# A change to a kernel

A Trainium2 kernel in Tile. Each change is traced through the code before it is run; then its result is given, and at the end why.

## The inputs

From the reference program:

~~~python
D_MODEL = 1024
BATCH = 1
SEQ = 1024
DEPTH = 2
N_MIXERS = 2
N_ATTN_LAYERS = (DEPTH + 1) // 2
N_POOL_LAYERS = DEPTH // 2
GRID_W = 64
EPS = 1e-6
HEAD_DIM = 64
N_HEADS = D_MODEL // HEAD_DIM
N_KV_HEADS = 4
GQA_GROUP = N_HEADS // N_KV_HEADS
Q_BLOCK = 128
ROPE_THETA = 10000.0
ROPE_PAIRS = HEAD_DIM // 4
QKV_DIM = (N_HEADS + 2 * N_KV_HEADS) * HEAD_DIM
POOL_WINDOWS = (2, 4, 8, 16)
N_POOL_GROUPS = len(POOL_WINDOWS)
POOL_GROUP_W = D_MODEL // N_POOL_GROUPS
MEM_LEN = 256
X_HEADS = 4
X_HEAD_DIM = D_MODEL // X_HEADS
D_FF = 2816
CONV_W = 3
kernel_name = "hybrid_axial_gqa_pool_encoder"
_drawn_inputs = setup_inputs
def setup_inputs(seed: int = 0) -> dict:
    key = jax.random.key(seed)
    ks = jax.random.split(key, 24)
    f32 = jnp.float32
    def nrm(k, shape, scale):
        return jax.random.normal(k, shape, f32) * scale
    def gain(k, shape):
        return 1.0 + 0.05 * jax.random.normal(k, shape, f32)
    na, nb = N_ATTN_LAYERS, N_POOL_LAYERS
    return {
        "x": nrm(ks[0], (BATCH, SEQ, D_MODEL), 1.0),
        "mem": nrm(ks[1], (BATCH, MEM_LEN, D_MODEL), 1.0),
        "attn_norm": gain(ks[2], (na, D_MODEL)),
        "attn_w_qkv": nrm(ks[3], (na, D_MODEL, QKV_DIM), D_MODEL ** -0.5),
        "attn_q_gain": gain(ks[4], (na, HEAD_DIM)),
        "attn_k_gain": gain(ks[5], (na, HEAD_DIM)),
        "attn_w_o": nrm(ks[6], (na, N_HEADS * HEAD_DIM, D_MODEL), (N_HEADS * HEAD_DIM) ** -0.5),
        "pool_norm": gain(ks[7], (nb, D_MODEL)),
        "pool_w": nrm(ks[8], (nb, N_POOL_GROUPS, POOL_GROUP_W, POOL_GROUP_W), POOL_GROUP_W ** -0.5),
        "pool_scale": gain(ks[9], (nb, D_MODEL)),
        "xattn_norm": gain(ks[10], (DEPTH, D_MODEL)),
        "mem_norm": gain(ks[11], (DEPTH, D_MODEL)),
        "xattn_w_q": nrm(ks[12], (DEPTH, D_MODEL, D_MODEL), D_MODEL ** -0.5),
        "xattn_w_kv": nrm(ks[13], (DEPTH, D_MODEL, 2 * D_MODEL), D_MODEL ** -0.5),
        "xattn_w_o": nrm(ks[14], (DEPTH, D_MODEL, D_MODEL), D_MODEL ** -0.5),
        "ffn_norm": gain(ks[15], (DEPTH, D_MODEL)),
        "ffn_w_up": nrm(ks[16], (DEPTH, D_MODEL, 2 * D_FF), D_MODEL ** -0.5),
        "ffn_conv_w": nrm(ks[17], (DEPTH, CONV_W, 2 * D_FF), CONV_W ** -0.5),
        "ffn_conv_b": nrm(ks[18], (DEPTH, 2 * D_FF), 0.02),
        "ffn_w_down": nrm(ks[19], (DEPTH, D_FF, D_MODEL), D_FF ** -0.5),
        "final_norm": gain(ks[20], (D_MODEL,)),
    }
def setup_inputs(seed=0):
    import zlib
    import numpy as np
    out = dict(_drawn_inputs(seed))
    spreads = {}
    factors = {'attn_norm': 8.0,
     'attn_q_gain': 8.0,
     'attn_k_gain': 8.0,
     'xattn_norm': 7.677,
     'mem_norm': 5.33,
     'ffn_conv_b': 9.59,
     'pool_norm': 3.791,
     'pool_scale': 3.934,
     'ffn_norm': 3.691}
    for name, (base, spread) in spreads.items():
        noise = np.random.default_rng([zlib.crc32(name.encode()), seed]).standard_normal(out[name].shape)
        drawn = base * np.exp(spread * noise) if base else spread * noise
        out[name] = __import__('jax').numpy.asarray(drawn.astype(out[name].dtype))
    for name, factor in factors.items():
        out[name] = (out[name] * factor).astype(out[name].dtype)
    return out
~~~

## The kernel

This version passes the check below. Parts that the changes do not touch are left out, as marked.

~~~python
from contextlib import ExitStack
from functools import partial
import numpy as np
import concourse.bass as bass
import concourse.tile as tile
from concourse import mybir
from concourse.masks import make_identity
F32 = mybir.dt.float32
F32R = mybir.dt.float32r
AF = mybir.ActivationFunctionType
OP = mybir.AluOpType
AX = mybir.AxisListType
P = 128
D = 1024
S = 1024
NT = S // P
NK = D // P
GRID_W = 64
EPS = 1e-6
HD = 64
NH = 16
NKV = 4
ROPE_THETA = 10000.0
ROPE_PAIRS = HD // 4
WINDOWS = (2, 4, 8, 16)
MEM = 256
XH = 4
XHD = D // XH
FF = 2816
NF = FF // P
PAD = 8
PIECE = P - 2 * PAD
NPIECE = -(-S // PIECE)
LAST = S - (NPIECE - 1) * PIECE
POOL_ORDER = ((0, "rest"), (2, "stage"), (3, "split"), (5, "norm"), (1, "fetch"), (10, "go"), (6, "split2"),
              (4, "stage2"), (12, "go2"), (4, "out"), (1, "scale"), (2, "mix"), (5, "turn"))
TA, E0, ES, EN = 0, 3, 2, 3
N_SLOTS = 20
def rope_tables():
    rows = S // GRID_W
    row = np.repeat(np.arange(rows, dtype=np.float32), GRID_W)
    col = np.tile(np.arange(GRID_W, dtype=np.float32), rows)
    inv = (np.float32(ROPE_THETA) ** (-np.arange(ROPE_PAIRS, dtype=np.float32) / np.float32(ROPE_PAIRS))).astype(np.float32)
    ang = np.stack([row[:, None] * inv, col[:, None] * inv], axis=1).astype(np.float32)
    c, s = np.cos(ang), np.sin(ang)
    cos = np.stack([c, c], axis=2).reshape(S, HD)
    sin = np.stack([-s, s], axis=2).reshape(S, HD)
    return np.ascontiguousarray(np.concatenate([cos, sin], axis=1).astype(np.float32))
def band_table():
    t = np.arange(S)
    parts = []
    for w in WINDOWS:
        lo, hi = np.clip(t - w // 2, 0, S), np.clip(t + w - w // 2, 0, S)
        inside = (t[:, None] >= lo[None, :]) & (t[:, None] < hi[None, :])
        b = inside / (hi - lo)[None, :].astype(np.float64) - np.eye(S)
        first, last = np.zeros((P, PIECE)), np.zeros((P, LAST))
        first[PAD:] = b[:P - PAD, :PIECE]
        last[:LAST + PAD] = b[S - LAST - PAD:, S - LAST:]
        parts += [b[PIECE - PAD:2 * PIECE + PAD, PIECE:2 * PIECE], first, last]
    return np.ascontiguousarray(np.concatenate(parts, axis=1).astype(np.float32))
def skewed(n, *stages):
    for step in range(n + max(lag for lag, _ in stages)):
        for lag, stage in stages:
            if 0 <= step - lag < n:
                stage(step - lag)
class Slots:
    def __init__(self, tiles):
        self.tiles = tiles
        self.freed = {(i, h): 0 for i in range(len(tiles)) for h in range(2)}
        self.clock = 0
    def whole(self):
        return [i for i in range(len(self.tiles)) if (i, 0) in self.freed and (i, 1) in self.freed]
    def get(self):
        i = min(self.whole(), key=lambda i: max(self.freed[i, 0], self.freed[i, 1]))
        del self.freed[i, 0], self.freed[i, 1]
        return i
    def put(self, *slots):
        self.put_half(*((i, h) for i in slots for h in range(2)))
    def get_half(self):
        h = min(self.freed, key=lambda h: (self.freed[h], (h[0], 1 - h[1]) in self.freed))
        del self.freed[h]
        return h
    def put_half(self, *hs):
        self.clock += 1
        for h in hs:
            self.freed[h] = self.clock
    def v(self, i, a):
        return self.tiles[i].rearrange("p (a b) -> p a b", a=a)
    def hv(self, h):
        return self.tiles[h[0]][:, h[1] * 1024:(h[1] + 1) * 1024]
class Seven:
    LO, HI = slice(0, 512), slice(512, 1024)
    def __init__(self, kn, w, columns, X, Xd, gain):
        self.kn, self.nc, self.R = kn, kn.nc, kn.R
        self.w, self.columns, self.X, self.Xd, self.gain = w, columns, X, Xd, gain
        self.H, self.raws, self.ops, self.bank, self.spare, self.ps, self.r = {}, {}, {}, {}, [], {}, {}
    def rows(self, t):
        self.nc.sync.dma_start(out=self.Xd[t * P:(t + 1) * P, :], in_=self.X[t])
        self.r[t] = self.kn.row_rstd(self.X[t])
    def norm(self, t):
        x = self.X[t]
        self.nc.vector.scalar_tensor_tensor(x, x, self.r.pop(t), self.gain, op0=OP.mult, op1=OP.mult)
    def turn(self, t):
        self.ps[t] = [self.kn.psB() for _ in range(2)]
        for b in range(NK):
            self.nc.tensor.transpose(self.ps[t][b // 4][:, b % 4 * P:(b % 4 + 1) * P],
                                     self.X[t][:, b * P:(b + 1) * P], self.kn.ident)
    def parts(self, name, t):
        if name not in self.H:
            self.H[name] = [self.R.get(), self.R.get()]
        return (self.R.v(s, 4)[:, :, t // 2 * P:(t // 2 + 1) * P] for s in self.H[name])
    def keep(self, name, t, src):
        self.kn.hi_lo(*self.parts(name, t), src.rearrange("p (a b) -> p a b", a=4))
    def late(self, name, t):
        lo, hi = self.LO, self.HI
        src = {"T2": self.X[t][:, hi], "T3": self.X[t][:, lo], "T4": self.X[t - 1][:, hi]}[name]
        self.keep(name, t, src)
    def sub(self, e, out, p, q):
        e.tensor_tensor(out=out, in0=p, in1=q, op=OP.subtract)
    def take1(self, t):
        nc, ps, lo, hi = self.nc, self.ps[t], self.LO, self.HI
        x, y = self.X[t - t % 2], self.X[t]
        nc.scalar.copy(y[:, lo], ps[0])
        if t % 2:
            self.sub(nc.vector, x[:, lo], ps[0], x[:, lo])
            self.sub(nc.vector, y[:, hi], ps[1], x[:, lo])
            self.sub(nc.vector, y[:, lo], ps[1], y[:, lo])
    def take2(self, t):
        nc, ps, lo, hi = self.nc, self.ps.pop(t), self.LO, self.HI
        x, y = self.X[t - t % 2], self.X[t]
        if t % 2 == 0:
            nc.scalar.copy(y[:, hi], ps[1])
            self.keep("B11", t, ps[0])
            self.keep("B21", t, ps[1])
        else:
            self.keep("T1", t, x[:, lo])
            self.keep("B22", t, ps[1])
            if t < 4:
                self.fourth(nc.gpsimd, t)
    def fourth(self, e, t):
        x, y, hi = self.X[t - 1], self.X[t], self.HI
        self.sub(e, x[:, hi], x[:, hi], y[:, hi])
    def load(self, f, js=(0, 1)):
        tiles = self.raws.setdefault(f, [])
        more = len(js) if js == (0,) else 4 - len(tiles)
        tiles.extend(self.spare.pop(0) if self.spare else self.kn.scr() for _ in range(more))
        for j in js:
            c = self.columns(f)[j]
            src = self.w[:, c:c + P].rearrange("(k p) n -> p k n", p=P)
            self.nc.sync.dma_start(out=tiles[j].rearrange("p (k n) -> p k n", k=NK), in_=src)
    def blocks(self, f):
        names = (("A11", "A12"), ("A21", "A22"), ("S1", "S2"), ("S3", "S4"))
        return {n: r[:, h * 512:(h + 1) * 512] for r, pair in zip(self.raws[f], names) for h, n in enumerate(pair)}
    def sums(self, f, *which):
        b = self.blocks(f)
        how = {"S1": ("A21", "A22", OP.add), "S2": ("S1", "A11", OP.subtract), "S4": ("A12", "S2", OP.subtract),
               "S3": ("A11", "A21", OP.subtract)}
        for n in which:
            p, q, op = how[n]
            self.nc.vector.tensor_tensor(out=b[n], in0=b[p], in1=b[q], op=op)
    def halves(self, h):
        return self.R.hv(h)[:, :512], self.R.hv(h)[:, 512:]
    def split(self, f, *names):
        for name in names:
            h = self.ops[f, name] = self.R.get_half()
            self.kn.hi_lo(*self.halves(h), self.blocks(f)[name])
    def product(self, f, left, right, out, start):
        R = self.R
        ah, al = (x.rearrange("p (k n) -> p k n", k=4) for x in self.halves(self.ops[f, left]))
        bh, bl = (R.v(s, 4) for s in self.H[right])
        for k in range(4):
            self.kn.mm3(out, ah[:, k], al[:, k], bh[:, k], bl[:, k], start and k == 0, k == 3, not start)
        R.put_half(self.ops.pop((f, left)))
    @staticmethod
    def half(u, h):
        return u.rearrange("p (t h c) -> p h t c", h=2, c=P)[:, h]
    def put(self, u, h, p):
        self.nc.scalar.copy(self.half(u, h), p.rearrange("p (t c) -> p t c", c=P))
    def add(self, u, h, p):
        u = self.half(u, h)
        self.nc.vector.tensor_tensor(out=u, in0=p.rearrange("p (t c) -> p t c", c=P), in1=u, op=OP.add)
    def p2(self, f):
        x = self.kn.psA()[:, :512]
        self.product(f, "A12", "B21", x, True)
        u = self.bank[f] = {"g": self.kn.scr()}
        return lambda: self.put(u["g"], 0, x)
    def p1(self, f):
        u = self.bank[f]
        z = u["z"] = self.kn.psB()
        self.product(f, "A11", "B11", z, True)
        return lambda: self.add(u["g"], 0, z)
    def p5(self, f):
        u = self.bank[f]
        y = u["y"] = self.kn.psB()
        self.product(f, "S1", "T1", y, True)
        u["v"] = self.kn.scr()
        return lambda: self.put(u["v"], 1, y)
    def p6(self, f):
        u = self.bank[f]
        self.product(f, "S2", "T2", u["z"], False)
        return lambda: self.put(u["g"], 1, u["z"])
    def p3(self, f):
        u = self.bank[f]
        self.product(f, "S4", "B22", u["y"], False)
        return lambda: self.add(u["g"], 1, u["y"])
    def p7(self, f):
        u = self.bank[f]
        self.product(f, "S3", "T3", u["z"], False)
        return lambda: self.add(u["v"], 1, u["z"])
    def p4(self, f):
        u = self.bank[f]
        self.product(f, "A22", "T4", u["z"], False)
        return lambda: self.put(u["v"], 0, u["z"])
    def begin(self, gemm, add, free, between, gate):
        late, split = self.late, self.split
# ... lines 216 to 238 left out
        read = {2: self.p2(0), 1: self.p1(0)}
# ... lines 240 to 244 left out
        read[2], read[0], read[5] = self.p2(1), self.p1(1), self.p5(0)
# ... lines 246 to 250 left out
        read[6] = self.p6(0)
# ... lines 252 to 256 left out
        read[3] = self.p3(0)
# ... lines 258 to 266 left out
        read[7] = self.p7(0)
# ... lines 268 to 274 left out
        read[4] = self.p4(0)
        self.sums(1, "S1")
        split(1, "S1")
        read[5] = self.p5(1)
# ... lines 279 to 285 left out
        read[5]()
    def done(self, f):
        self.spare.extend(self.raws.pop(f)[1 if f == 1 else 0:])
class Kernel:
    def __init__(self, ctx, tc, a, out):
        self.ctx, self.tc, self.nc, self.a, self.out = ctx, tc, tc.nc, a, out
        pool = lambda name, **k: ctx.enter_context(tc.tile_pool(name=name, bufs=1, **k))
        self.cst = pool("cst")
        self.rp = pool("rslots")
        self.fp = pool("fp")
        self.st = pool("st")
        self.R = Slots([self.rp.tile([P, 2048], F32R, name=f"R{i}") for i in range(N_SLOTS)])
        nc = self.nc
        self.ident = self.cst.tile([P, P], F32, name="ident")
        make_identity(nc, self.ident)
        self.mh = self.cst.tile([P, 8], F32, name="mh")
        nc.vector.memset(self.mh, -0.5)
    def psA(self):
        return self.ps.tile([P, 1024], F32, name="pA", bufs=self.banks[0])
    def psB(self):
        return self.ps.tile([P, 512], F32, name="pB", bufs=self.banks[1])
    def psum(self, name, *banks):
        self.banks = banks
        self.ps = self.tc.tile_pool(name=name, bufs=1, space=bass.MemoryType.PSUM, reuse_waits="tile")
        return self.ps
    def scr(self):
        return self.fp.tile([P, 1024], F32, name="scr", bufs=6)
    def stat(self, n, name):
        return self.st.tile([P, n], F32, name=name, bufs=4)
    def hi_lo(self, hi, lo, src, scale=None):
        nc = self.nc
        if scale is None:
            nc.scalar.activation(hi, src, AF.Copy)
            nc.vector.tensor_tensor(out=lo, in0=src, in1=hi.bitcast(F32), op=OP.subtract)
        else:
            nc.scalar.activation(hi, src, AF.Copy, scale=scale)
            nc.vector.scalar_tensor_tensor(lo, src, scale, hi.bitcast(F32), op0=OP.mult, op1=OP.subtract)
    def load_w(self, hi, lo, src, a):
        rv = self.scr().rearrange("p (a b) -> p a b", a=a)
        self.nc.sync.dma_start(out=rv, in_=src)
        self.hi_lo(hi, lo, rv)
    def load_piece(self, w, c0, slots):
        src = w[:, c0:c0 + 256].rearrange("(k p) n -> p k n", p=P)
        h, l = (self.R_(s).rearrange("p (a b) -> p a b", a=8) for s in slots)
        for g in range(2):
            self.load_w(h[:, 4 * g:4 * g + 4], l[:, 4 * g:4 * g + 4], src[:, 4 * g:4 * g + 4, :], 4)
    def stage_piece(self, w, c0, slots, gs=(0, 1)):
        src = w[:, c0:c0 + 256].rearrange("(k p) n -> p k n", p=P)
        h, l = (self.R_(s).rearrange("p (a b) -> p a b", a=8) for s in slots)
        parts = []
        for g in gs:
            raw = self.scr().rearrange("p (a b) -> p a b", a=4)
            self.nc.sync.dma_start(out=raw, in_=src[:, 4 * g:4 * g + 4, :])
            parts.append(lambda raw=raw, g=g: self.hi_lo(h[:, 4 * g:4 * g + 4], l[:, 4 * g:4 * g + 4], raw))
        return parts
    def R_(self, s):
        return self.R.tiles[s] if isinstance(s, int) else s
    def load_rows(self, w, n):
        slots = [self.R.get() for _ in range(4)]
        src = w[:, n * 512:(n + 1) * 512].rearrange("(k p) n -> p k n", p=P)
        for g in range(2):
            h, l = (self.R.v(s, 4) for s in slots[2 * g:2 * g + 2])
            for k in range(2):
                self.load_w(h[:, 2 * k:2 * k + 2], l[:, 2 * k:2 * k + 2],
                            src[:, 4 * g + 2 * k:4 * g + 2 * k + 2, :], 2)
        return slots
    def bcast(self, row):
        t = self.scr()
        n = row.shape[0]
        self.nc.sync.dma_start(out=t[:, :n], in_=bass.AP(tensor=row.tensor, offset=row.offset, ap=[[0, P], [1, n]]))
        return t[:, :n]
    def rstd(self, ss, n, width):
        nc = self.nc
        m = ss.shape[0]
        ms = self.stat(n, "ms")[:m]
        nc.gpsimd.tensor_scalar(ms, ss, 1.0 / width, EPS, op0=OP.mult, op1=OP.add)
        r = self.stat(n, "rs")[:m]
        nc.gpsimd.tensor_tensor(out=r, in0=ms, in1=self.mh[:m, :n], op=OP.pow)
        return r
    def row_rstd(self, x, junk=None):
        ss = self.stat(1, "ss")[:x.shape[0]]
        junk = self.psA() if junk is None else junk
        self.nc.scalar.activation(junk, x, AF.Square, accum_out=ss)
        return self.rstd(ss, 1, D)
    def normed(self, x, gain, dst):
        r = self.row_rstd(x, None if x is dst else dst)
        self.nc.vector.scalar_tensor_tensor(dst, x, r, gain, op0=OP.mult, op1=OP.mult)
    def transposed(self, src, put):
        for g in range(2):
            p = self.psB().rearrange("p (a b) -> p a b", a=4)
            for k in range(4):
                b = 4 * g + k
                self.nc.tensor.transpose(p[:, k, :], src[:, b * P:(b + 1) * P], self.ident)
            put(g, p)
    def mm3(self, out, ah, al, bh, bl, start, stop, more=False):
        mm = partial(self.nc.tensor.matmul, skip_group_check=more)
        mm(out, ah, bh, start=start, stop=False)
        mm(out, ah, bl, start=False, stop=False)
        mm(out, al, bh, start=False, stop=stop)
    def put_T(self, slots, t):
        def put(g, p):
            h, l = (self.R.v(s, 4)[:, :, (t % 4) * P:(t % 4 + 1) * P] for s in slots[2 * g:2 * g + 2])
            self.hi_lo(h, l, p)
        return put
    def blk(self, slots, k, cols):
        h, l = slots[2 * (k // 4):2 * (k // 4) + 2]
        return self.R.v(h, 4)[:, k % 4, cols], self.R.v(l, 4)[:, k % 4, cols]
    def project(self, w, lhs, X, norm, free, ahead):
        ws = None
        go = []
        for n in range(2):
            ws = self.load_rows(w, n)
            def gemm(t):
                p = self.psB()
                for k in range(NK):
                    self.mm3(p, *lhs(t, k), *self.blk(ws, k, slice(0, 512)), k == 0, k == NK - 1)
                x = X[t][:, n * 512:(n + 1) * 512]
                self.nc.vector.tensor_tensor(out=x, in0=p, in1=x, op=OP.add)
                if n:
                    norm[0](t)
                    free(t)
                    if t == NT - 3:
                        go.append(ahead())
            def turn(t):
                if t == NT - 1:
                    go[0]()
                norm[1](t)
            skewed(NT, (0, gemm), *([(1, turn)] if n else []))
            self.R.put(*ws)
    def norm_into(self, X, gain):
        hT, hs = [], {}
        def first(t):
            hs[t] = self.scr()
            self.normed(X[t], gain, hs[t])
        def second(t):
            if t % 4 == 0:
                hT.append([self.R.get() for _ in range(4)])
            self.transposed(hs.pop(t), self.put_T(hT[t // 4], t))
        return (first, second), hT
    def attention(self):
        nc, R, a, tc = self.nc, self.R, self.a, self.tc
        w = a["attn_w_qkv"][0]
        xin = a["x"][0]
        K = [[R.get() for _ in range(2)] for _ in range(2)]
        V = [R.get() for _ in range(2)]
        units = [(j, hh, i) for j in range(NT // 2) for hh in range(NH) for i in range(2)]
        Q, prs, OT, sums = {}, {}, [], {}
        def scores(u):
            if u in prs:
# ... lines 435 to 453 left out
        def early(u):
            if u < EN:
                scores(u)
        with tc.tile_pool(name="qk", bufs=1, reuse_waits="tile") as qk, self.psum("psq", 1, 6) as self.ps:
            T = [qk.tile([P, 2048], F32R, name=f"T{i}") for i in range(2)]
            wk, wv, w0 = [T[0], T[1]], [R.get(), R.get()], [R.get(), R.get()]
            gain = None
            tabs = {}
            def tables():
                tab = qk.tile([P, NT, 2, HD], F32, name="tab")
                nc.sync.dma_start(out=tab.rearrange("p t i c -> p t (i c)"),
                                  in_=a["rope"].rearrange("(t p) c -> p t c", p=P))
                gq = self.cst.tile([P, HD], F32, name="gq")
                gk = self.cst.tile([P, HD], F32, name="gk")
# ... lines 468 to 471 left out
                for dst, g in ((tk, gk), (tab, gq)):
                    nc.gpsimd.tensor_tensor(out=dst[:, :, 0], in0=tab[:, :, 0],
                                            in1=g[:, None, :].to_broadcast([P, NT, HD]), op=OP.mult)
                    d6, t6 = (x[:, :, 1].rearrange("p t (x i c) -> p t x i c", x=2, i=2) for x in (dst, tab))
                    g4 = g.rearrange("p (x i c) -> p x i c", x=2, i=2)
                    for x in range(2):
                        for i in range(2):
                            nc.gpsimd.tensor_tensor(out=d6[:, :, x, i], in0=t6[:, :, x, i],
                                                    in1=g4[:, None, x, 1 - i].to_broadcast([P, NT, ROPE_PAIRS]),
                                                    op=OP.mult)
                tabs["k"], tabs["q"] = tk, tab
            hT = [[R.get() for _ in range(4)] for _ in range(2)]
            def lhs(t):
                return lambda k: self.blk(hT[t // 4], k, slice((t % 4) * P, (t % 4 + 1) * P))
            def piece_gemm(p, t, ws):
                wh, wl = (self.R_(s).rearrange("p (a b) -> p a b", a=8) for s in ws)
                for k in range(NK):
                    ah, al = lhs(t)(k)
                    self.mm3(p, ah, al, wh[:, k], wl[:, k], k == 0, k == NK - 1)
            def head_rstd(p):
                ss = self.stat(4, "ss4")
                sq = qk.tile([P, 256], F32, name="sq", bufs=2)
                nc.scalar.activation(sq, p, AF.Square)
                nc.vector.tensor_reduce(ss, sq.rearrange("p (h c) -> p h c", h=4), axis=AX.X, op=OP.add)
                return self.rstd(ss, 4, HD)
            def roped(p, r, tab, t):
                qn = qk.tile([P, 256], F32, name="qn", bufs=2)
                q3 = qn.rearrange("p (h c) -> p h c", h=4)
                nc.vector.tensor_tensor(out=q3, in0=p.rearrange("p (h c) -> p h c", h=4),
                                        in1=r[:, :, None].to_broadcast([P, 4, HD]), op=OP.mult)
                b = qk.tile([P, 256], F32, name="rb", bufs=2)
                q5 = qn.rearrange("p (h x i c) -> p h x i c", h=4, x=2, i=2)
                b5 = b.rearrange("p (h x i c) -> p h x i c", h=4, x=2, i=2)
                s5 = tab[:, t, 1].rearrange("p (x i c) -> p x i c", x=2, i=2)
                for i in range(2):
                    nc.vector.tensor_tensor(out=b5[:, :, :, i, :], in0=q5[:, :, :, 1 - i, :],
                                            in1=s5[:, None, :, i, :].to_broadcast([P, 4, 2, ROPE_PAIRS]), op=OP.mult)
                nc.vector.tensor_tensor(out=q3, in0=q3, in1=tab[:, t, 0][:, None, :].to_broadcast([P, 4, HD]), op=OP.mult)
                nc.gpsimd.tensor_tensor(out=qn, in0=qn, in1=b, op=OP.add)
                return q3
            def split_k(kr, half):
                kst = R.hv(half)[:, :768].rearrange("p (h i c) -> p h i c", h=4, i=3)
                nc.scalar.activation(kst[:, :, 0:3:2], kr[:, :, None, :].to_broadcast([P, 4, 2, HD]), AF.Copy)
                nc.vector.tensor_tensor(out=kst[:, :, 1], in0=kr, in1=kst[:, :, 0].bitcast(F32), op=OP.subtract)
                return kst
            def turn_k(kst, t):
                for i in range(2):
                    p = self.psB().rearrange("p (a b) -> p a b", a=4)
                    for h in range(4):
                        nc.tensor.transpose(p[:, h, :], kst[:, h, i:i + 2].rearrange("p a b -> p (a b)").bitcast(F32),
                                            self.ident)
                    o = R.v(K[i][t // 4], 4)[:, :, (t % 4) * P:(t % 4 + 1) * P]
                    (nc.vector.tensor_copy if i else nc.scalar.copy)(o, p)
            def split_q(q3):
                qst = qk.tile([P, 4, 2 * HD], F32R, name="qst", bufs=3)
                self.hi_lo(qst[:, :, :HD], qst[:, :, HD:], q3)
                return qst
            def turn_q(qst, t, slot):
                p = self.psB().rearrange("p (a b) -> p a b", a=4)
                for h in range(4):
                    nc.tensor.transpose(p[:, h, :], qst[:, h, :].bitcast(F32), self.ident)
                nc.scalar.copy(R.v(slot, 4)[:, :, (t % 4) * P:(t % 4 + 1) * P], p)
            sets = {(0, 0): w0}
            order = [(half, g) for half in range(2) for g in range(NKV)]
            items = [None] * NT + [(half, g, t) for half, g in order for t in range(4 * half, 4 * half + 4)]
            hs, ps, rs, turned = {}, {}, {}, {}
            kst = [R.get_half() for _ in range(2)]
            def load(i):
                hs[i] = self.scr()
                nc.sync.dma_start(out=hs[i], in_=xin[i * P:(i + 1) * P, :])
            def prepare(i):
                if i < NT:
                    self.normed(hs[i], gain, hs[i])
            def turn_h(i):
                if i < NT:
                    self.transposed(hs.pop(i), self.put_T(hT[i // 4], i))
            def gemm(i):
# ... lines 549 to 559 left out
                if t % 4 == 0:
                    Q[g, half] = R.get()
                piece_gemm(p[:, :256], t, ws)
                rs[i] = head_rstd(p[:, :256])
                if t % 4 == 3:
                    if ws is w0:
                        R.put(*w0)
                    if g == NKV - 1:
                        R.put(*hT[half])
            def rope(i):
                t = i if i < NT else items[i][2]
                turned[i] = roped(ps.pop(i)[:, :256], rs.pop(i), tabs["k" if i < NT else "q"], t)
            def split(i):
                turned[i] = split_k(turned[i], kst[i % 2]) if i < NT else split_q(turned[i])
            def turn(i):
                if i < NT:
                    turn_k(turned.pop(i), i)
                    if i == NT - 1:
                        R.put_half(*kst)
                else:
                    half, g, t = items[i]
                    turn_q(turned.pop(i), t, Q[g, half])
            def piece(n):
                sets[order[n]] = w0 if n == 0 else wk if n % 2 else wv
                return self.stage_piece(w, order[n][1] * 256, sets[order[n]])
            def step(i):
                for lag, stage in ((3, split), (2, rope)):
                    if 0 <= i - lag < len(items):
                        stage(i - lag)
# ... lines 589 to 594 left out
                if 0 <= i < NT - 3:
                    load(i + 3)
                prepare(i + 2)
                if i == 0:
# ... lines 599 to 606 left out
            with tc.manual_schedule():
                load(0)
                gain = self.bcast(a["attn_norm"][0])
                prepare(0)
                k0, k1 = self.stage_piece(w, NH * HD, wk)
                k0()
                load(1)
                k1()
                turn_h(0)
# ... lines 616 to 618 left out
                v1()
                load(2)
                for i in range(len(items) + TA):
                    step(i)
# ... lines 623 to 626 left out
        with tc.tile_pool(name="at", bufs=1, reuse_waits="tile") as at:
            PT = [[at.tile([P, 2048], F32R, name=f"PT{i}{j}") for j in range(2)] for i in range(2)]
            def parts(u):
                return (x.rearrange("p (a b) -> p a b", a=8) for x in PT[u // 2 % 2])
            def turn_p(u):
                ph, pl = parts(u)
                c = slice(u % 2 * P, (u % 2 + 1) * P)
                self.transposed(prs.pop(u), lambda g, p: self.hi_lo(ph[:, 4 * g:4 * g + 4, c], pl[:, 4 * g:4 * g + 4, c], p))
            def values(u):
# ... lines 636 to 639 left out
                if hh == 0:
                    OT.append([R.get(), R.get()])
                ph, pl = parts(u)
                o = self.psB()[:, :256]
# ... lines 644 to 647 left out
                if hh % 2 == 0:
                    sums[0] = at.tile([P, 256], F32, name="osum", bufs=2)
                oo = sums[0][(hh % 2) * HD:(hh % 2 + 1) * HD]
                nc.scalar.copy(oo, o[HD:])
                nc.vector.tensor_tensor(out=oo, in0=o[:HD], in1=oo, op=OP.add)
                if hh % 2:
                    hi, lo = (R.v(x, 8)[:, hh // 2] for x in OT[j])
                    nc.gpsimd.tensor_scalar(hi, sums[0], 1.0, 1.0, op0=OP.mult, op1=OP.mult)
                    nc.gpsimd.tensor_tensor(out=lo, in0=sums[0], in1=hi.bitcast(F32), op=OP.subtract)
                if hh % 4 == 3:
                    if j % 2:
# ... lines 659 to 662 left out
    def memory_T(self, i):
        nc, R = self.nc, self.R
        gain = self.bcast(self.a["mem_norm"][i])
        mT = [R.get(), R.get()]
        for t in range(MEM // P):
            h = self.scr()
            nc.sync.dma_start(out=h, in_=self.a["mem"][0][t * P:(t + 1) * P, :])
            self.normed(h, gain, h)
            def put(g, p, t=t):
                hi, lo = (R.v(s, 8)[:, 4 * g:4 * g + 4, t * P:(t + 1) * P] for s in mT)
                self.hi_lo(hi, lo, p)
            self.transposed(h, put)
        return mT
    def memory(self, i, mT):
        nc, R = self.nc, self.R
        w = self.a["xattn_w_kv"][i]
        kT, v = [R.get(), R.get()], [R.get(), R.get()]
        mh, ml = (R.v(s, 8) for s in mT)
        def part(c):
            ws = [R.get(), R.get()]
            self.load_piece(w, c * 256, ws)
            wh, wl = (R.v(s, 8) for s in ws)
            for m in range(2):
                p = self.psB()[:, :256]
                cols = slice(m * P, (m + 1) * P)
                for k in range(NK):
                    if c < 4:
                        self.mm3(p, wh[:, k, cols], wl[:, k, cols], mh[:, k], ml[:, k], k == 0, k == NK - 1)
                    else:
                        self.mm3(p, mh[:, k, cols], ml[:, k, cols], wh[:, k], wl[:, k], k == 0, k == NK - 1)
                if c < 4:
                    self.hi_lo(R.v(kT[0], 8)[:, 2 * c + m], R.v(kT[1], 8)[:, 2 * c + m], p)
                else:
                    cc = slice((c - 4) * 256, (c - 3) * 256)
                    self.hi_lo(R.v(v[0], 2)[:, m, cc], R.v(v[1], 2)[:, m, cc], p)
# ... lines 698 to 701 left out
    def cross_piece(self, i, c):
        ws = [self.R.get(), self.R.get()]
        self.load_piece(self.a["xattn_w_q"][i], c * 256, ws)
        return ws
    def cross_q(self, qT, c, half, ws, hT, ms=(0, 1)):
        R = self.R
        wh, wl = (R.v(s, 8) for s in ws)
        if not ms[0]:
            qT[c, half] = R.get()
        qv = R.tiles[qT[c, half]].rearrange("p (m i n) -> p m i n", m=2, i=2)
        for m in ms:
# ... lines 713 to 718 left out
    def cross(self, i, hT, qT, ws):
        nc, R = self.nc, self.R
        for c in range(XH):
# ... lines 722 to 725 left out
            for half in range(2):
                if (c, half) not in qT:
                    self.cross_q(qT, c, half, ws, hT)
                if c == XH - 1:
# ... lines 730 to 737 left out
        def scores(t):
# ... lines 739 to 748 left out
            pr = prs[t] = self.scr()
            p3 = pr.rearrange("p (h m) -> p h m", h=XH)
            rs = self.stat(4, "sum4")
            for h in range(XH):
                nc.scalar.activation(p3[:, h], s[:, h], AF.Exp, bias=nm[:, h:h + 1], accum_out=rs[:, h:h + 1])
            ri = self.stat(4, "inv4")
            nc.vector.reciprocal(ri, rs)
            for h in range(XH):
                nc.gpsimd.tensor_scalar(p3[:, h], p3[:, h], ri[:, h:h + 1], 1.0, op0=OP.mult, op1=OP.mult)
            if t % 4 == 3:
                R.put(*(qT[h, half] for h in range(XH)))
        def turn(t):
            if t < 2:
                PT[t] = [R.get() for _ in range(4)]
            self.transposed(prs.pop(t), self.put_T(PT[t % 2], t // 2))
        def values(half, ms):
            pt = PT[half]
            if not ms[0]:
                O.append([R.get() for _ in range(4)])
            o = O[half]
            for m in ms:
# ... lines 770 to 795 left out
    def conv_table(self, i):
        nc, a = self.nc, self.a
        cw = self.scr()
        c3 = cw[:2 * NF, :512].rearrange("p (j c) -> p j c", j=4)
        nc.sync.dma_start(out=c3[:, :3], in_=a["ffn_conv_w"][i].rearrange("j (f c) -> f j c", c=P))
        nc.sync.dma_start(out=c3[:, 3], in_=a["ffn_conv_b"][i].rearrange("(f c) -> f c", c=P))
        def turn():
            cp = self.psB()[:, :4 * 2 * NF].rearrange("p (j f) -> p j f", j=4)
            for j in range(4):
                nc.tensor.transpose(cp[:, j, :], c3[:, j, :], self.ident[:2 * NF, :2 * NF])
            self.cv = self.cst.tile([P, 4, 2 * NF], F32, name="conv")
            nc.vector.tensor_copy(self.cv, cp)
        return turn
    def ffn(self, i, w, lhs, X, free, late):
        nc, R, a = self.nc, self.R, self.a
        Xd = self.tc.dram_tile([S, D], F32, name=f"Xd{i}")
        U = Seven(self, a["ffn_w_up"][i], lambda f: (f * P, (NF + f) * P), X, Xd, self.bcast(a["ffn_norm"][i]))
        def gemm(n, t):
            ps[t] = self.psB()
            for k in range(NK):
                self.mm3(ps[t], *lhs(t, k), *self.blk(ws[n], k, slice(0, 512)), k == 0, k == NK - 1)
        def add(n, t):
            x = X[t][:, n * 512:(n + 1) * 512]
            nc.vector.tensor_tensor(out=x, in0=ps.pop(t), in1=x, op=OP.add)
        def freed(n, t):
            if t == NT - 1:
                R.put(*ws[n])
            if n:
                free(t)
# ... lines 825 to 827 left out
    def ffn_main(self, i, U, X, Xd, late, begin):
        nc, R = self.nc, self.R
        wd = self.a["ffn_w_down"][i]
        G = self.tc.dram_tile([FF, S], F32, name=f"G{i}")
        C = {}
        def taps(name, j):
            def centre(f):
                u, c = U.bank[f][name], self.scr()
                C[name, f] = c
                nc.scalar.activation(c, u, AF.Identity, scale=self.cv[:, 1, j + f:j + f + 1],
                                     bias=self.cv[:, 3, j + f:j + f + 1])
            def left(f):
                u, c = U.bank[f][name], C[name, f]
                nc.vector.scalar_tensor_tensor(c[:, 1:], u[:, :S - 1], self.cv[:, 0, j + f:j + f + 1], c[:, 1:],
                                               op0=OP.mult, op1=OP.add)
            def right(f):
                u, c = U.bank[f].pop(name), C[name, f]
                nc.vector.scalar_tensor_tensor(c[:, :S - 1], u[:, 1:], self.cv[:, 2, j + f:j + f + 1], c[:, :S - 1],
                                               op0=OP.mult, op1=OP.add)
            return centre, left, right
        G0, G1, G2 = taps("g", 0)
        V0, V1, V2 = taps("v", NF)
        def silu(f):
            nc.scalar.activation(C["g", f], C["g", f], AF.Silu)
        def gated(f):
            c = C.pop(("v", f))
            nc.vector.tensor_tensor(out=c, in0=c, in1=C.pop(("g", f)), op=OP.mult)
            nc.sync.dma_start(out=G[f * P:(f + 1) * P, :], in_=c)
        rounds = [list(range(f, min(f + 4, NF))) for f in range(0, NF, 4)]
        hl = {}
        def operand(kind, f):
            raw = self.scr()
            nc.sync.dma_start(out=raw, in_=(G if kind == "g" else wd)[f * P:(f + 1) * P, :])
            hs = hl[kind, f] = [R.get_half(), R.get_half()]
            self.hi_lo(R.hv(hs[0]), R.hv(hs[1]), raw)
        first = [(kind, f) for f in rounds[0] for kind in ("g", "d")]
        A12, A11, S1, S2, S4, S3, A22 = "A12", "A11", "S1", "S2", "S4", "S3", "A22"
        p2 = lambda f: U.p2(f + 1)
        def sums(n, *names):
            return lambda f: f + n < NF and U.sums(f + n, *names)
        def split(*names):
            return lambda f: f + 1 < NF and U.split(f + 1, *names)
        def ahead(f):
            if f == NF - 1:
                operand(*first.pop(0))
        def load(f):
            if f + 2 < NF:
                U.load(f + 2)
        def done(f):
            if f + 1 < NF:
                U.done(f + 1)
        def back(what):
            return lambda f: what(f - 1)
        steady = ((U.p1, load, back(V1), split(A12), ahead), (U.p5, back(V2), split(A11), ahead),
                  (U.p6, back(gated), split(S1), ahead), (U.p3, G0, split(S2), sums(1, S4, S3), ahead),
                  (U.p7, G1, split(S4), ahead), (p2, G2, split(S3), silu),
                  (U.p4, V0, split(A22), done, sums(2, S1, S2), ahead))
        second = ((U.p6, lambda f: U.split(f, S3, A22), lambda f: U.done(f), back(G1)),
                  (U.p3, back(G2), back(silu), back(V0), lambda f: U.sums(f + 1, S1, S2), split(A12)),
                  (U.p7, back(V1), G0, split(A11)), (p2, load, back(V2), lambda f: U.sums(f + 1, S4, S3), split(S1)),
                  (U.p4, G1, split(S2), back(gated), G2, silu, V0, split(S4, S3, A22), done, sums(2, S1, S2)))
        def pair(f, todo):
            for product, *then in todo:
                read = product(f) if product is not p2 or f + 1 < NF else lambda: None
                read()
                for what in then:
                    what(f)
        with self.tc.manual_schedule():
            begin((lambda: G0(0),))
            pair(1, second)
            for f in range(2, NF - 1):
                pair(f, steady)
        pair(NF - 1, steady)
        V1(NF - 1)
        V2(NF - 1)
        gated(NF - 1)
        for s in U.H.values():
            R.put(*s)
        free = list(U.spare)
        for t in range(NT):
            X[t] = free[t]
            nc.sync.dma_start(out=X[t], in_=Xd[t * P:(t + 1) * P, :])
        while first:
            operand(*first.pop(0))
        def down(t, fs):
            for n in range(2):
                p = self.psB()
                for k, f in enumerate(fs):
                    gh, gl = (R.hv(h)[:, t * P:(t + 1) * P] for h in hl["g", f])
                    dh, dl = (R.hv(h)[:, n * 512:(n + 1) * 512] for h in hl["d", f])
                    self.mm3(p, gh, gl, dh, dl, k == 0, k == len(fs) - 1)
                x = X[t][:, n * 512:(n + 1) * 512]
                nc.vector.tensor_tensor(out=x, in0=p, in1=x, op=OP.add)
        def free_round(fs):
            for f in fs:
                for kind in "gd":
                    R.put_half(*hl.pop((kind, f)))
        for r, fs in enumerate(rounds[:-1]):
            nxt = [(kind, f) for f in rounds[r + 1] for kind in ("g", "d")]
            if r == len(rounds) - 2:
                late()
            for t in range(NT):
                if nxt:
                    operand(*nxt.pop(0))
                down(t, fs)
            free_round(fs)
        return lambda t: down(t, rounds[-1]), lambda: free_round(rounds[-1])
    def pool_weights(self):
        nc, R, a = self.nc, self.R, self.a
        g8 = self.scr()
        nc.sync.dma_start(out=g8[:NK, :P], in_=a["pool_norm"][0].rearrange("(k p) -> k p", p=P))
        gp = self.psB()[:, :NK]
        nc.tensor.transpose(gp, g8[:NK, :P], self.ident[:NK, :NK])
        gain = self.st.tile([P, NK], F32, name="pgain")
        nc.vector.tensor_copy(gain, gp)
        sc = self.bcast(a["pool_scale"][0]).rearrange("p (g c) -> p g c", g=4)
        wp = [R.get(), R.get()]
        wsrc = a["pool_w"][0].rearrange("g (k p) c -> p (g k) c", p=P)
        for g in range(2):
# ... lines 947 to 955 left out
        return wp, band
    def pool_mixer(self, X, wp, band, before, done, ready):
        nc, R, a = self.nc, self.R, self.a
        wh, wl = (R.v(s, 8) for s in wp)
# ... lines 960 to 962 left out
        def fetch(j):
            y = Y[j] = self.scr()
            n0, n1 = j * PIECE - PAD, min(j * PIECE + PIECE + PAD, S)
            for t in range(max(n0, 0) // P, (n1 - 1) // P + 1):
                c0, c1 = max(n0, t * P, 0), min(n1, (t + 1) * P)
                nc.sync.dma_start(out=y[c0 - n0:c1 - n0], in_=X[t][c0 - t * P:c1 - t * P])
            if j == 0:
                nc.sync.dma_start(out=y[:PAD], in_=X[0][:PAD])
        def rows(j):
            return PAD + LAST if j == NPIECE - 1 else P
        def scale(j):
            y = Y[j][:rows(j)]
            junk = R.get_half()
            rs = self.row_rstd(y, R.hv(junk)[:rows(j)])
            R.put_half(junk)
            nc.scalar.activation(y, y, AF.Copy, scale=rs)
        def mix(j):
            p = self.psA().rearrange("p (c n) -> p c n", c=NK)
            c0, n = {0: (PIECE, PIECE), NPIECE - 1: (2 * PIECE, LAST)}.get(j, (0, PIECE))
            y = Y.pop(j)[:rows(j)]
            for c in range(NK):
                nc.tensor.matmul(p[:, c, :n], y[:, c * P:(c + 1) * P], band[:rows(j), c // 2, c0:c0 + n],
                                 start=True, stop=True)
            for t in range(j * PIECE // P, (j * PIECE + n - 1) // P + 1):
                if t not in mT:
                    mT[t] = [R.get_half(), R.get_half()]
                c0, c1 = max(j * PIECE, t * P), min(j * PIECE + n, (t + 1) * P)
                h, l = (R.hv(x).rearrange("p (c n) -> p c n", c=NK)[:, :, c0 - t * P:c1 - t * P] for x in mT[t])
                self.hi_lo(h, l, p[:, :, c0 - j * PIECE:c1 - j * PIECE])
        def out(t):
            p = self.psA()
            m = mT.pop(t)
            for g in range(4):
                for k in range(2):
                    b = 2 * g + k
                    ah, al = (R.hv(h)[:, b * P:(b + 1) * P] for h in m)
                    self.mm3(p[:, g * 256:(g + 1) * 256], ah, al, wh[:, b], wl[:, b], k == 0, k == 1)
            nc.vector.tensor_tensor(out=X[t], in0=p, in1=X[t], op=OP.add)
            R.put_half(*m)
        ws, parts = [], {}
        def load(g):
            if not g:
                ws.extend((R.get(), R.get()))
            parts[g], = self.stage_piece(a["xattn_w_q"][1], 0, ws, (g,))
        qT = {}
        ready["q"] = qT, ws
        def go(m):
            self.cross_q(qT, 0, 0, ws, hT, (m,))
        def rest(t):
            before(t)
            if t == NT - 1:
                done()
        stages = {"rest": rest, "fetch": fetch, "scale": scale, "mix": mix, "out": out, "norm": norm[0], "turn": norm[1],
                  "stage": lambda t: t == 0 and load(0), "split": lambda t: t == 0 and parts[0](),
                  "stage2": lambda t: t == 0 and load(1), "split2": lambda t: t == 0 and parts[1](),
                  "go": lambda t: t == 0 and go(0), "go2": lambda t: t == 0 and go(1)}
        with self.tc.manual_schedule():
            for step in range(NT + 8):
                for lag, stage in POOL_ORDER:
                    t = step - lag
                    if stage in ("fetch", "scale", "mix"):
                        last = NT - 1 if stage == "fetch" else NT
                        js = range(last, NPIECE) if t == last else range(t, t + 1) if t < last else []
                    else:
                        js = [t]
                    for j in js:
                        if 0 <= j < (NPIECE if stage in ("fetch", "scale", "mix") else NT):
                            stages[stage](j)
        R.put(*wp)
        return hT
    def run(self):
        nc, R, a = self.nc, self.R, self.a
        OT = self.attention()
        xp = self.ctx.enter_context(self.tc.tile_pool(name="xres", bufs=1, reuse_waits="tile"))
        X = [xp.tile([P, D], F32, name=f"X{t}") for t in range(NT)]
        for t in range(NT):
            nc.sync.dma_start(out=X[t], in_=a["x"][0][t * P:(t + 1) * P, :])
        def lhs(t, k):
            return (R.v(s, 8)[:, k, (t % 2) * P:(t % 2 + 1) * P] for s in OT[t // 2])
        def free(t):
            if t % 2:
                R.put(*OT[t // 2])
        ready = {}
        def cross_ahead(i, hT):
            ready["q"] = {}, self.cross_piece(i, 0)
            return lambda: self.cross_q(ready["q"][0], 0, 0, ready["q"][1], hT)
        norm, hT = self.norm_into(X, self.bcast(a["xattn_norm"][0]))
        self.project(a["attn_w_o"][0], lhs, X, norm, free, lambda: cross_ahead(0, hT))
        for i in range(2):
            O = self.cross(i, hT, *ready["q"])
            def lhs(t, k):
                return self.blk(O[t % 2], k, slice(t // 2 * P, (t // 2 + 1) * P))
            def free(t):
                if t >= NT - 2:
                    R.put(*O[t % 2])
            def late():
                if i == 0:
                    ready["pool"] = self.pool_weights()
            rest, done = self.ffn(i, a["xattn_w_o"][i], lhs, X, free, late)
            if i == 0:
                hT = self.pool_mixer(X, *ready["pool"], rest, done, ready)
            else:
                gain = self.bcast(a["final_norm"])
                def last(t):
                    h = self.scr()
                    r = self.row_rstd(X[t], h)
                    n = 2 if t == NT - 1 else 1
                    for g in range(n):
                        c = slice(g * D // n, (g + 1) * D // n)
                        nc.vector.scalar_tensor_tensor(h[:, c], X[t][:, c], r, gain[:, c], op0=OP.mult, op1=OP.mult)
                        nc.sync.dma_start(out=self.out[0][t * P:(t + 1) * P, c], in_=h[:, c])
                skewed(NT, (0, rest), (1, last))
_INS = ["x", "mem", "attn_norm", "attn_w_qkv", "attn_q_gain", "attn_k_gain", "attn_w_o", "pool_norm", "pool_w",
        "pool_scale", "xattn_norm", "mem_norm", "xattn_w_q", "xattn_w_kv", "xattn_w_o", "ffn_norm", "ffn_w_up",
        "ffn_conv_w", "ffn_conv_b", "ffn_w_down", "final_norm"]
def build(shapes):
    import concourse.bacc as bacc
    nc = bacc.Bacc("TRN2", target_bir_lowering=False, num_devices=1, dynamic_dma_scratch_size=1024)
    a = {n: nc.dram_tensor(f"in_{n}", s, F32, kind="ExternalInput").ap() for n, s in shapes.items()}
    out = nc.dram_tensor("out_0", (1, S, D), F32, kind="ExternalOutput").ap()
    with tile.TileContext(nc) as tc:
        with ExitStack() as ctx:
            Kernel(ctx, tc, a, out).run()
    return nc
def kernel(**inputs):
    from concourse.bass_utils import run_bass_kernel_spmd
    arrays = {n: np.ascontiguousarray(inputs[n]) for n in _INS}
    arrays["rope"] = rope_tables()
    arrays["band"] = band_table()
    nc = build({n: v.shape for n, v in arrays.items()})
    r = run_bass_kernel_spmd(nc, [{f"in_{n}": v for n, v in arrays.items()}], core_ids=[0])
    return r.results[0]["out_0"]
~~~

## The check

Each version is built for the chip and then run in the instruction-level simulator with its race detector on. The run must end, and the outputs must be finite and agree with the reference within bounds. A version can fail by a data race, a semaphore race, a deadlock, NaN or inf, wrong values, a read of memory that it has not written, or a refusal by the build. The simulator fills memory that was never written with NaN and refuses most reads of bytes that still belong to an earlier tile. Tile gives a tile its slot at its first write; tiles of one tag take their slots in the order in which the code first writes them, while other ready work may be reordered; a deadlock over slots is found when the kernel is built.

## Change 1, to the kernel above

~~~diff
--- before.py
+++ after.py
@@ -878,25 +878,34 @@
                 U.done(f + 1)
         def back(what):
             return lambda f: what(f - 1)
-        steady = ((U.p1, load, back(V1), split(A12), ahead), (U.p5, back(V2), split(A11), ahead),
-                  (U.p6, back(gated), split(S1), ahead), (U.p3, G0, split(S2), sums(1, S4, S3), ahead),
-                  (U.p7, G1, split(S4), ahead), (p2, G2, split(S3), silu),
-                  (U.p4, V0, split(A22), done, sums(2, S1, S2), ahead))
-        second = ((U.p6, lambda f: U.split(f, S3, A22), lambda f: U.done(f), back(G1)),
-                  (U.p3, back(G2), back(silu), back(V0), lambda f: U.sums(f + 1, S1, S2), split(A12)),
-                  (U.p7, back(V1), G0, split(A11)), (p2, load, back(V2), lambda f: U.sums(f + 1, S4, S3), split(S1)),
-                  (U.p4, G1, split(S2), back(gated), G2, silu, V0, split(S4, S3, A22), done, sums(2, S1, S2)))
+        here = lambda *names: lambda f: U.split(f, *names)
+        read = None
+        steady = ((U.p1, load, split(A12), ahead, back(V1), read), (U.p5, split(A11), ahead, back(V2), read),
+                  (U.p6, split(S1), ahead, back(gated), read), (U.p3, split(S2), sums(1, S4, S3), ahead, read, G0),
+                  (U.p7, split(S4), ahead, read, G1), (p2, split(S3), G2, read, silu),
+                  (U.p4, split(A22), done, ahead, sums(2, S1, S2), read, V0))
+        second = ((U.p6, here(S3, A22), lambda f: U.done(f), back(G1), read),
+                  (U.p3, split(A12), back(G2), back(silu), back(V0), read),
+                  (U.p7, split(A11), back(V1), read, G0),
+                  (p2, load, sums(1, S1), split(S1), back(V2), read),
+                  (U.p4, sums(1, S2), split(S2), back(gated), read, V0))
+        third = ((U.p1, sums(0, S4), here(S4), back(G1), read), (U.p5, sums(0, S3), here(S3), back(G2), read, back(silu)),
+                 (U.p6, here(A22), lambda f: U.done(f), load, back(V1), read), (U.p3, split(A12), back(V2), read, G0),
+                 (U.p7, split(A11), back(gated), read, G1), (p2, sums(1, S1), split(S1), G2, read, silu),
+                 (U.p4, sums(1, S2), split(S2), read, V0))
+        fourth = ((U.p1, sums(0, S4), here(S4), back(V1), read), (U.p5, sums(0, S3), here(S3), back(V2), read),
+                  (U.p6, here(A22), lambda f: U.done(f), load, split(A12), back(gated), read), (U.p3, split(A11), sums(1, S1, S2), read, G0),
+                  (U.p7, split(S1, S2), read, G1), (p2, sums(1, S4, S3), split(S4), G2, read, silu),
+                  (U.p4, split(S3, A22), done, sums(2, S1, S2), read, V0))
         def pair(f, todo):
             for product, *then in todo:
-                read = product(f) if product is not p2 or f + 1 < NF else lambda: None
-                read()
+                reading = product(f) if product is not p2 or f + 1 < NF else lambda: None
                 for what in then:
-                    what(f)
+                    what(f) if what else reading()
         with self.tc.manual_schedule():
             begin((lambda: G0(0),))
-            pair(1, second)
-            for f in range(2, NF - 1):
-                pair(f, steady)
+            for f in range(1, NF - 1):
+                pair(f, {1: second, 2: third, 3: fourth}.get(f, steady))
         pair(NF - 1, steady)
         V1(NF - 1)
         V2(NF - 1)
~~~

### Trace

**Step 1, the diff.**
- `here(*names)` splits blocks of the current f. `read = None` becomes a marker inside the tuples.
- `steady` keeps its products and moves the PSUM read later in each entry.
- `second` loses `done(2)`, `sums(2, ...)` and the splits of S4, S3, A22 for f+1. G1, G2 and silu of f=1 leave it too.
- `third` (f=2) and `fourth` (f=3) are new.
- `pair` calls the read where the marker stands. The loop runs f = 1..20 through a dictionary, and f=21 still uses `steady`.
- Touched: R halves, `scr` tiles (6 buffers), `raws`/`spare`, and the PSUM tiles x, y, z. No shape or index changes.

**Step 2, one read per product?** `z` is shared by P1, P6, P7 and P4, and the later ones add with `start=False`. A lost or late read would change values. Counting markers: steady has 7 in 7 entries, second 5 in 5, third 7 in 7, fourth 7 in 7. `what(f) if what else reading()` runs each read inside its own entry, before the next `product(f)`. So `add(u["g"], 0, z)` is traced before P6 writes z, and Tile orders the matmul behind it. At f=21 the p2 entry sets `reading` to the empty lambda. The name `read` in `begin` is another scope.

**Step 3, are g and v complete before their taps?** g needs the reads of p2, p1, p6, p3; v needs p5, p7, p4.
- Steady, third and fourth: G0 stands after the read in the p3 entry, V0 after the read in the p4 entry.
- Second: G0(1) stands in p7, after p3's read; V0(1) follows p4's read.

**Step 4, tap chains by hand.**
- f=0: G0 goes to `begin`; in second come G1, G2, silu, V0, V1, V2, gated.
- f=1: G0 and V0 in second; in third G1 (p1), G2 and then silu (p5), V1 (p6), V2 (p3), gated (p7).
- f=2: G0, G1, G2, silu, V0 in third; V1, V2, gated in fourth.
- f=3: same in fourth, with its tail in the first steady. f=21: the three calls after `pair` finish it.

Each chain occurs once and in order. `bank[f].pop("g")` in G2 follows every read that looks up `u["g"]`, so no key is missing.

**Step 5, operands: is each half split before its product?**
- f=2: second makes A12 (p3), A11 (p7), S1 (p2) and S2 (p4). Third makes S4 at p1, S3 at p5, A22 at p6. p2(2) comes after A12; P3, P7 and P4 come after S4, S3 and A22.
- f=3: third makes A12, A11, S1, S2; fourth makes S4, S3, A22 at p1, p5, p6.
- f=4: fourth makes A12 (p6), A11 (p3), S1 and S2 (p7), S4 (p2), S3 and A22 (p4). All seven exist before steady.
- f=5: steady at f=4 splits S1 at p6. Its sum is made by fourth's `sums(2, S1, S2)`, with 3+2=5. S4 and S3 come at p3.
- f=1: S3 and A22 as before; S2 and S4 come from `begin`, partly left out and unchanged.

**Step 6, sums.** S2 needs S1, S4 needs S2, S3 needs only A11 and A21. Each block has its own 512 columns, so splitting S1 before S2 is computed overwrites nothing. For f=2, S1 is made in p2, S2 in p4, S4 in third's p1 by `sums(0, S4)`. The raw tiles are still in `raws[2]`, since `done(2)` comes at p6. In fourth, S1 and S2 of 4 precede S4 and S3.

**Step 7, raw tiles.** The count at entry is set in lines left out, but the first event stays the same: done(1), then load(3) in p2, as before. Call the spare after that load q. Third: done(2) gives q+4, load(4) returns to q. Fourth: done(3), load(5) return to q; done(4) gives q+4. Steady f=4: load(6) takes four. No load finds fewer than the old order did, so no extra `scr` is taken, and the final spare count is unchanged. In third, load(4) overwrites tiles just read by `here(A22)`. They are the same tile objects, so Tile's WAR tracking makes the DMA wait.

**Step 8, can six `scr` buffers lock up?** Live tiles in code order:
- Second, p7: v0, Cg0, Cv0, g1, v1, Cg1 = 6. p2 entry: V2(0) ends v0, then the read writes g2: 6. The old order wrote g2 before V2(0), a seventh, whose release came from VectorE without needing that write. p4: gated frees two, V0(1) adds Cv1: 5.
- Third: starts with g1, v1, Cg1, Cv1, g2 = 5. p5: G2 ends g1, v2 enters: 5. p3: V2 ends v1, Cg2 enters: 5. p7: gated leaves 3. p4: 4.
- Fourth and steady: 4 at the start, v(f) enters after V2: 4.
- f=21: `ahead` adds one short-lived raw: 5.

A wait for a slot therefore points only to earlier code, and no cycle forms.

**Step 9, R halves.** The seven H names hold 14 slots, leaving 12 halves. Before steady fewer operands are ready than before. At f=21, six operands are live at entry; P1 pops one and `ahead` takes two: 7, then 8, 9, 10, 11, and 12 after P4. That fits exactly, as `product` returns its half before `ahead`.

**Step 10, fragmentation.** A changed order of frees may pair the 12 halves differently, and later `get()` needs whole slots. Six operands take all 12, and `get_half` is oldest first. Round 1 takes H halves, round 2 the last 8 of H plus 8 of the 12, round 3 the other 4 plus 12 of H, round 4 sixteen of H. At `late` all 12 are free again, so their six slots are whole. Parts of `pool_weights` and `pool_mixer` are left out; a shortage there is possible but not shown.

**Step 11, engines and races.** No new instruction kind appears; copies from PSUM stay on ScalarE and adds on VectorE. Moving a read past splits places them on the same tiles' tracked edges. The Trainium skill's page "PSUM — Partial Sum Buffer" warns of two engines in one bank at once; the reads of z stay ordered against its matmuls through the tile z.

**Step 12, forecast.** No fault was met. The riskiest access is P6 adding into z after the delayed read of P1. It is closed by `what(f) if what else reading()`, which finishes every entry before the next `product(f)`. The remaining doubt is slot pairing in lines left out. The version is expected to pass.

Verdict before the run: it passes the check (chance of passing: 90 in 100).

### Result

The version passed the check. It also gave the right result on a Trainium2 chip.

## Why change 1 passed

A near version deadlocked:

~~~text
DeadlockException: Deadlock detected!
Tile scr_10629 (needed by I-10634, InstTensorCopy from kernel.py::178) is waiting for a slot of tag 'scr' (without tag= or offset=, a tile's tag is its name) of pool 'fp' (bufs=6); all of that tag's slots are held by scr_10484, scr_10549, scr_10564, scr_10590, scr_10605, scr_10606.
If the tiles on a line above must be live at the same time, raise bufs= for their tag or give some of them another tag.
  line 1101, in kernel: nc = build({n: v.shape for n, v in arrays.items()})
  line 1092, in build: with tile.TileContext(nc) as tc:
~~~

From that version to this one:

~~~diff
--- before.py
+++ after.py
@@ -890,10 +890,10 @@
                   (p2, load, sums(1, S1), split(S1), back(V2), read),
                   (U.p4, sums(1, S2), split(S2), back(gated), read, V0))
-        third = ((U.p1, load, sums(0, S4), here(S4), back(G1), read), (U.p5, sums(0, S3), here(S3), back(G2), read, back(silu)),
-                 (U.p6, here(A22), lambda f: U.done(f), back(V1), read), (U.p3, split(A12), back(V2), read, G0),
+        third = ((U.p1, sums(0, S4), here(S4), back(G1), read), (U.p5, sums(0, S3), here(S3), back(G2), read, back(silu)),
+                 (U.p6, here(A22), lambda f: U.done(f), load, back(V1), read), (U.p3, split(A12), back(V2), read, G0),
                  (U.p7, split(A11), back(gated), read, G1), (p2, sums(1, S1), split(S1), G2, read, silu),
                  (U.p4, sums(1, S2), split(S2), read, V0))
-        fourth = ((U.p1, load, sums(0, S4), here(S4), back(V1), read), (U.p5, sums(0, S3), here(S3), back(V2), read),
-                  (U.p6, here(A22), lambda f: U.done(f), split(A12), back(gated), read), (U.p3, split(A11), sums(1, S1, S2), read, G0),
+        fourth = ((U.p1, sums(0, S4), here(S4), back(V1), read), (U.p5, sums(0, S3), here(S3), back(V2), read),
+                  (U.p6, here(A22), lambda f: U.done(f), load, split(A12), back(gated), read), (U.p3, split(A11), sums(1, S1, S2), read, G0),
                   (U.p7, split(S1, S2), read, G1), (p2, sums(1, S4, S3), split(S4), G2, read, silu),
                   (U.p4, split(S3, A22), done, sums(2, S1, S2), read, V0))
~~~

The easiest place to break is the raw-tile reuse in `load`: `self.spare.pop(0) if self.spare else self.kn.scr()`. A short `spare` list draws on the same six `scr` slots that hold the banks and taps. Delaying the splits keeps f=2's raw tiles alive into `third`. What keeps it right is `lambda f: U.done(f), load` in the P6 entry: four tiles return before four are taken, and `fourth` does the same.

The near version had `load` in the P1 entry of both, before `done(f)`. Its message fits `third` at f=2, likely at the copy in `put` for P5's `v`, scr_10629. After `back(G2)` the live tiles are v1, Cg1, g2 and Cv1, likely scr_10484, scr_10549, scr_10564 and scr_10590. The adjacent scr_10605 and scr_10606 are likely the two DMA targets among fresh raw tiles. The message's numbers fit an empty `spare` list: with four tiles made by that load, counting every tile and instruction from scr_10605 reaches scr_10629 exactly. The other two raw tiles hold no slot yet, because `sums` writes them first. v1 is released only by `back(V2)` in the later P3 entry. On VectorE that call stands behind the subtract of `here(A22)`, which needs a ScalarE activation that `manual_schedule` keeps behind the blocked copy, so the copy waits for ever. With `load` after `done(2)` there are four held tiles at that point, and v2 is the fifth.

The rule comes from the message (`bufs=6`, all slots held) together with the code's release order.

The trace in hindsight. The forecast was right. Steps 7 and 8 decided it: no load takes an extra `scr`, and the count at P5 of `third` is five; both recount correctly. Step 12 names P6 adding into z as the riskiest access, while the near version broke at the load order that step 7 had closed. Step 7's "load(4) overwrites tiles just read by `here(A22)`" rests on an unprinted spare count. The numbers in the message fit a count of zero, and then the statement holds: `pop(0)` returns the four f=2 tiles in order, and the first two are the DMA targets. The half counts of step 9 recount to 12. The pass settles step 10's doubt about slot pairing in left-out lines.

To carry over. When a reordering delays the last use of recycled tiles, check that each refill still comes after the call that returns them, and count the live tiles of the fallback tag at every new allocation.
